# A change to a kernel

A Trainium2 kernel in raw Bass. Each change is traced through the code before it is run; then its result is given, and at the end why.

## The inputs

From the reference program:

~~~python
D_MODEL = 1024
BATCH = 1
SEQ = 256
DEPTH = 2
N_MIXERS = 2
N_A_LAYERS = (DEPTH + 1) // 2
N_B_LAYERS = DEPTH // 2
DA_HEADS = 8
DA_HEAD_DIM = 64
DA_V_DIM = 2 * DA_HEAD_DIM
Q_BLOCK = 128
REL_BUCKETS = 32
REL_MAX_EXACT = REL_BUCKETS // 2
REL_MAX_DIST = 128
SGU_CHUNK = 128
SGU_WIDTH = D_MODEL
SGU_GROUPS = 8
SGU_GROUP_DIM = SGU_WIDTH // SGU_GROUPS
D_FF = 2816
N_MOD = 9
EPS = 1e-6
NEG_INF = -1e30
NEG_INF_2 = -1e30
HG_HEADS = 8
HG_DK = 128
HG_DV = D_MODEL // HG_HEADS
HG_CHUNK = 64
NSA_HEADS = 16
NSA_KV = 4
NSA_GROUP = NSA_HEADS // NSA_KV
NSA_HD = D_MODEL // NSA_HEADS
CMP_LEN = 32
CMP_STRIDE = 16
SEL_LEN = 64
SEL_TOPK = 16
WINDOW = 512
Q_BLOCK_2 = 32
FORCED_SCORE = 1e4
CONV_W = 3
_drawn_inputs = setup_inputs
def setup_inputs(seed=0):
    out = dict(first_inputs(seed))
    for name, value in second_inputs(seed + 1).items():
        if name != "x":
            out[name + "_2"] = value
    return out
def setup_inputs(seed=0):
    import zlib
    import numpy as np
    out = dict(_drawn_inputs(seed))
    spreads = {}
    factors = {'attn_q_norm': 3.136,
     'attn_k_norm': 3.774,
     'attn_lq2': 7.289,
     'attn_lk2': 5.095,
     'sgu_ln_g': 3.271,
     'sgu_ln_b': 8.0,
     'norm_mix_2': 4.391,
     'norm_ffn_2': 6.942,
     'final_norm_2': 8.887,
     'hg_gnorm_2': 8.0,
     'nsa_cmp_pe_2': 35.663,
     'ffn_conv_b_2': 8.0}
    for name, (base, spread) in spreads.items():
        noise = np.random.default_rng([zlib.crc32(name.encode()), seed]).standard_normal(out[name].shape)
        drawn = base * np.exp(spread * noise) if base else spread * noise
        out[name] = __import__('jax').numpy.asarray(drawn.astype(out[name].dtype))
    for name, factor in factors.items():
        out[name] = (out[name] * factor).astype(out[name].dtype)
    return out
~~~

## The kernel

This version passes the check below. Parts that the changes do not touch are left out, as marked.

~~~python
import math
from contextlib import ExitStack
import numpy as np
import concourse.bass as bass
from concourse import mybir
F32 = mybir.dt.float32
F32R = mybir.dt.float32r
U32 = mybir.dt.uint32
I32 = mybir.dt.int32
ALU = mybir.AluOpType
ACT = mybir.ActivationFunctionType
AX = mybir.AxisListType.X
P = 128
SEQ = 256
NT = SEQ // P
D = 1024
KB = D // P
# ... lines 18 to 21 left out
RAW = 6
SPL = 3
WARM = 8
# ... lines 25 to 32 left out
NSA_HEADS = 16
NSA_KV = 4
NSA_HPG = NSA_HEADS // NSA_KV
NSA_HD = 64
CMP_LEN = 32
CMP_STRIDE = 16
NC = (SEQ - CMP_LEN) // CMP_STRIDE + 1
FAR = 1e32
FFN_SLABS = 3 * FI
PHASES = ["F0", "A", "F1", "F2", "G", "F3", "H", "C0", "N", "C1"]
SLABS_OF = {"A": 16, "G": 12, "H": 20, "N": 15}
BASE = {}
_n = 0
for _p in PHASES:
    BASE[_p] = _n
    _n += SLABS_OF.get(_p, FFN_SLABS)
FFNS = [p for p in PHASES if p[0] in "FC"]
V2 = 2 * N_MOD
MODS = {"F0": (0, 1, 2), "A": (3, 4, 5), "F1": (6, 7, 8), "F2": (9, 10, 11), "G": (12, 13, 14),
# ... lines 52 to 58 stand in the diff
        OPND[_p + "o"] = len(OPND)
# ... lines 60 to 67 left out
def build(nc, T, out):
    phases = PHASES
    nslabs = sum(SLABS_OF.get(p, FFN_SLABS) for p in phases)
    with ExitStack() as ctx:
        def sb(name, cols, dt=F32):
            return ctx.enter_context(nc.sbuf_tensor(name, [P, cols], dt))
        def sem(name):
            return ctx.enter_context(nc.semaphore(name))
# ... lines 76 to 79 left out
        ada_acc = sb("ada_acc", D)
# ... lines 81 to 98 left out
        def view(a, b):
            return work[:, a:b]
# ... lines 101 to 127 left out
        first_bias = small[:, 56:60]
        dacc = ctx.enter_context(nc.psum_tensor("dacc", [P, NT * D], F32))
        up = ctx.enter_context(nc.psum_tensor("up", [P, 2 * 512], F32))
        misc = ctx.enter_context(nc.psum_tensor("misc", [P, 2 * 512], F32))
        def bank(t, j):
            return t[:, j * 512:(j + 1) * 512]
# ... lines 134 to 154 left out
        S = {n: sem(n) for n in names}
        hi_done, lo_done, slab_used = S["hi_done"], S["lo_done"], S["slab_used"]
# ... lines 157 to 159 left out
            def link(ins):
                count[0] += 1
                ins.then_inc(s, 1)
                eng.wait_ge(s, count[0])
# ... lines 164 to 194 left out
            return T["ffn_w_up_2"][l][:, 0:DFF], T["ffn_w_up_2"][l][:, DFF:2 * DFF], T["ffn_w_down_2"][l]
# ... lines 196 to 202 stand in the diff
                n += KB
# ... lines 204 to 207 left out
        def x_before(norm):
            i = norm_list.index(norm)
            return x_count(phases[i - 1]) if i else KB
        def after(p):
            return BASE[p] + SLABS_OF.get(p, FFN_SLABS) + 1
        def normed_count(p):
            return KB * (phases.index(p) + 1)
# ... lines 215 to 221 stand in the diff
            o = (4 + int(p[1])) * P + 22 * w + 2 * i + j
# ... lines 223 to 226 left out
        gate_first, up_first = view(5120, 5632), view(5632, 6144)
        RW = SEQ + 2
# ... lines 229 to 235 left out
        qT = view(0, 2048)
# ... lines 237 to 258 left out
        ks_t, kw_t, kc_t, vc_t = (view(2048 + 512 * j, 2560 + 512 * j) for j in range(4))
        vs_sb, vw_sb = view(4096, 4608), view(4608, 5120)
        w1_sb = [view(5120 + 2048 * j, 7168 + 2048 * j) for j in range(2)]
        w2_sb = [view(9216 + 64 * j, 9280 + 64 * j) for j in range(2)]
        n_prob = [view(5120 + 768 * j, 5888 + 768 * j) for j in range(3)]
        n_pt = [view(7424 + 768 * j, 8192 + 768 * j) for j in range(2)]
        gates = view(9344, 9440)
        kc2 = view(9440, 9500)
        vc_sb = view(9504, 9760)
# ... lines 268 to 274 stand in the diff
        def col_slab(w, c0):
            v = w[:, c0:c0 + 256].rearrange("(k p) n -> p k n", p=P)
            return [(lambda t, a=a: t.rearrange("p (k n) -> p k n", k=KB)[:, 4 * a:4 * a + 4, :],
                     v[:, 4 * a:4 * a + 4, :]) for a in range(2)]
# ... lines 279 to 281 left out
        def mixer_slabs(p):
# ... lines 283 to 290 left out
            if p == "H":
                w = T["hg_w_in_2"][0]
                return ([col_slab(w, (1024 + 256 * m) % 2048) for m in range(8)]
                        + [row_slab(w[:, 2048:3072], m) for m in range(4)]
                        + [col_slab(w, 3072 + 256 * m) for m in range(4)]
# ... lines 296 to 302 stand in the diff
                    c0 = ((m // 2) * 2 * NSA_HPG + g * NSA_HPG + 2 * (m % 2)) * NSA_HD
# ... lines 304 to 310 stand in the diff
                for g in range(2):
                    r0 = ((m // 2) * 2 * NSA_HPG + g * NSA_HPG + 2 * (m % 2)) * NSA_HD
                    src.append((lambda t, g=g: t[g * 64:(g + 1) * 64, :].rearrange("p (b n) -> p b n", b=2),
                                wo[r0:r0 + P, :].rearrange("(b r) n -> r b n", b=2)))
# ... lines 315 to 321 stand in the diff
        PE_MIX, ACT_MIX, DVE_MIX = {}, {}, {}
        ab_banks = [bank(up, 0), bank(up, 1)] + [bank(dacc, j) for j in range(4)]
        sgu_banks = [bank(up, 0), bank(up, 1), bank(dacc, 0), bank(dacc, 1)]
        last_banks = [bank(up, 0), bank(up, 1), bank(dacc, 0), bank(dacc, 1)]
        nsa_banks = [bank(up, 0), bank(up, 1), bank(misc, 0), bank(misc, 1)] + [bank(dacc, j) for j in range(4)]
# ... lines 327 to 340 left out
        def act_head_squares(act, inst, first, src):
            for j in range(src.shape[1] // P):
# ... lines 343 to 345 left out
                o = 512 + (n % 4) * P
# ... lines 347 to 353 stand in the diff
                if m == 0:
                    pe.wait_ge(S["mod_done"], left_vector("A") + 1)
                if m >= 2:
                    pe.wait_ge(S["rs_done"], m - 1)
                pe.matmul(bank(misc, m % 2), pair_ones[:, :], sq_sb[m % 2], start=True, stop=True).then_inc(S["ss_done"], 1)
# ... lines 359 to 417 left out
        def act_attention(act, link, split_hi, split_hi_next, head_norm, gain_root_row):
# ... lines 419 to 441 left out
            def exps(h):
                act.wait_ge(S["maxed"], h + 1)
                for j, (o, n) in enumerate(((0, SEQ), (3 * P, SEQ), (SEQ, P), (3 * P + SEQ, P))):
                    s = prob[h % 3][:, o:o + n]
                    last = act.activation(s, s, ACT.Exp, bias=nmax[:, 4 * (h % 3) + j:4 * (h % 3) + j + 1],
                                          accum_out=sums[:, 4 * (h % 3) + j:4 * (h % 3) + j + 1])
                    last.then_inc(S["expd"], 1)
            def probs_back(h):
                act.wait_ge(S["turned_p"], h + 1)
                act.copy(attn[h % 3], bank(dacc, h % 2)[:, 0:3 * P]).then_inc(S["p_done"], 1)
            def result(h):
                act.wait_ge(S["pv_done"], h + 1)
                act_head_squares(act, 0, 2 * h, bank(dacc, 2 + h % 2)[:, 0:SEQ])
                act.copy(qT[:, h * SEQ:(h + 1) * SEQ], bank(dacc, 2 + h % 2)[:, 0:SEQ]).then_inc(S["o_done"], 1)
# ... lines 456 to 462 left out
            head_norm(0, head_gain)
# ... lines 464 to 470 stand in the diff
                a = lam_in[:, P * i:P * i + 64]
# ... lines 472 to 476 left out
            def scale_qk(m):
                dve.wait_ge(S["rs_done"], m + 1)
                link(dve.reciprocal(rs_sb[m % 2], rs_sb[m % 2]))
                dst = (qT, kT)[m // 4][:, (m % 4) * 512:(m % 4 + 1) * 512]
# ... lines 481 to 527 left out
            for m in range(1, 3):
                split_lo(b + 12 + m + 2)
# ... lines 530 to 536 stand in the diff
                row_product(b + m, operand_stat(m), m == 0, m == 3, normed_count("G") - KB + 2 * m + 2)
# ... lines 538 to 542 left out
            pe.wait_ge(S["mod_done"], left_vector("G") + 1)
# ... lines 544 to 563 left out
        def act_gating(act, link, split_hi, split_hi_next, head_norm, gain_root_row):
            b = BASE["G"]
            for m in range(9):
# ... lines 567 to 572 left out
                if m == 6:
                    act.wait_ge(S["ln_stats"], 1)
                    var = bn_out.rearrange("p (t s) -> p t s", s=2)[:, :, 1]
                    act.activation(var, var, ACT.Sqrt, bias=eps_col).then_inc(S["ln_sqrt"], 1)
                if m >= 5:
                    act.wait_ge(slab_used, b + m)
                    act.activation(qT[:, (m - 5) * 512:(m - 4) * 512], sgu_banks[m - 5],
                                   ACT.Gelu).then_inc(S["gelu_done"], 1)
            for c in range(4):
                act.wait_ge(S["gated"], c + 1)
                act.copy(operand_hi[:, c * 512:(c + 1) * 512], qT[:, c * 512:(c + 1) * 512]).then_inc(S["gated_hi"], 1)
# ... lines 584 to 590 stand in the diff
                for h in range(2):
                    link(dve.bn_stats(bn[:, 6 * h:6 * h + 6], vg_sb[:, t * D + 512 * h:t * D + 512 * (h + 1)]))
# ... lines 593 to 647 left out
        def hgrn_pool_levels(pool):
            for n in range(4 * len(LEVELS)):
                a, w, m, f = level_halves(n)
                o = slice(a * 512, (a + 1) * 512)
                for h, t in ((0, kT), (1, qT)):
                    pool.wait_ge(S["level_exp"], 2 * n + h + 1)
# ... lines 654 to 660 stand in the diff
                if m >= 6:
# ... lines 662 to 726 left out
        def act_hgrn(act, link, split_hi, split_hi_next, head_norm, gain_root_row):
# ... lines 728 to 764 left out
            for n in range(4 * len(LEVELS)):
# ... lines 766 to 769 left out
                src = f(b_sb[:, a * 512:(a + 1) * 512], 1) if m == P else f(t, 1)
# ... lines 771 to 779 left out
            head_norm(1, cols[:, 2 * P + 97:2 * P + 98])
# ... lines 781 to 787 stand in the diff
            link(dve.tensor_tensor(lb_tmp[:, 0:8], l0, lb_tmp[:, 16:24], ALU.subtract))
# ... lines 789 to 887 left out
        def nsa_head(n):
            bb, f = n // 2, n % 2
# ... lines 890 to 894 left out
# ... lines 895 to 901 stand in the diff
# ... lines 902 to 911 left out
            for n in range(NSA_HEADS):
                bb, f, _, _, slope = nsa_head(n)
                link(pool.tensor_scalar(cb[:, f, :, bb, :], cd, -slope, None, ALU.mult))
            link(pool.memset(late_row, 1.0))
# ... lines 916 to 962 stand in the diff
            def scores(n):
                bb, f, p, _, _ = nsa_head(n)
                r = slice(64 * f, 64 * f + 64)
                if n >= 2:
                    pe.wait_ge(S["nb_done"], n - 1)
# ... lines 968 to 974 stand in the diff
# ... lines 975 to 988 left out
            def values(n):
# ... lines 990 to 994 left out
                pe.matmul(o, vc_sb[0:NC, p * P:(p + 1) * P], c_pt[n % 2][0:NC, :], start=True, stop=False,
                          skip_group_check=True)
                for br, v in enumerate((vs_sb, vw_sb)):
                    pt = n_pt[n % 2][:, br * 3 * P:(br + 1) * 3 * P]
                    pe.matmul(o, v[:, p * P:(p + 1) * P], pt[:, 0:SEQ], start=False, stop=False, skip_group_check=True)
# ... lines 1000 to 1042 stand in the diff
                    s = n_prob[n % 3][:, o:o + w]
                    i = 4 * (n % 3) + j
                    act.activation(s, s, ACT.Exp, bias=n_nmax[:, i:i + 1],
                                   accum_out=n_sums[:, i:i + 1]).then_inc(S["nexp_done"], 1)
            def probs_back(n):
                act.wait_ge(S["npt_pe"], n + 1)
                if n >= 2:
                    act.wait_ge(S["npv_pe"], n - 1)
                act.copy(n_pt[n % 2], dacc[:, 0:768])
                act.copy(c_pt[n % 2][0:NC, :], dacc[0:NC, 768:1024]).then_inc(S["npt_done"], 1)
            def result(n):
                bb, f, _, _, _ = nsa_head(n)
                r = slice(64 * f, 64 * f + 64)
                act.wait_ge(S["npv_pe"], n + 1)
                act.copy(qT[r, bb * SEQ:(bb + 1) * SEQ],
                         bank(dacc, 2 + n % 2)[r, 0:SEQ]).then_inc(S["no_done"], 1)
                if n % 4 == 3:
# ... lines 1060 to 1078 stand in the diff
                w = windows[q].rearrange("p (l f b n) -> p l f b n", f=2, b=2, n=NC)
                o = 3 * P + a * CMP_LEN + q * CMP_STRIDE
                dve.wait_ge(S["nk_done"], a + 1)
                if a:
                    dve.wait_ge(S["hid_pe"], q + 1)
                for f in range(2):
                    r = slice(64 * f, 64 * f + 64)
                    for blk in range(2):
                        ins = dve.tensor_tensor(w[r, :, f, blk, :], src[r, blk, q:q + NC, :].rearrange("p n s -> p s n"),
# ... lines 1088 to 1118 stand in the diff
                    for t in range(NT):
                        c = c_sum[:, (f * NT + t) * KB:(f * NT + t + 1) * KB].rearrange("p (g h) -> p g h", g=2)
# ... lines 1121 to 1126 left out
            def bias_and_max(n):
# ... lines 1128 to 1134 left out
                early = pr[:, 512:768].rearrange("p (r k) -> p r k", r=2)
# ... lines 1136 to 1142 stand in the diff
                dve.tensor_reduce(m[:, 2:4], late, AX, ALU.max, negate=True).then_inc(S["nmax_done"], 1)
            def scale(n):
# ... lines 1145 to 1157 left out
            def operand_rest(c):
                o = slice(c * 512, (c + 1) * 512)
# ... lines 1160 to 1165 stand in the diff
                if n == 0:
# ... lines 1167 to 1177 stand in the diff
            return view(8192, 9216) if v == 1 else ada_acc
# ... lines 1179 to 1187 left out
        def ada_load(eng, v, k, it=0, source=None):
# ... lines 1189 to 1199 left out
        def _(sp):
# ... lines 1201 to 1252 left out
            for i, name in enumerate(("attn_lq1", "attn_lk1", "attn_lq2", "attn_lk2")):
                sp.dma_start(lam_in[:, 64 * i:64 * i + 64], T[name].to_broadcast([P, 64])).then_inc(S["lam_in"], 16)
            sp.dma_start(rel_tab[0:HEADS, :], T["rel_bias"].rearrange("b h -> h b"),
# ... lines 1256 to 1261 stand in the diff
                        sp.dma_start(dst, bass.AP(tensor=rel_dram.tensor, offset=rel_dram.offset + o,
                                                  ap=[[HEADS * REL_W - 1, P], [REL_W, HEADS], [1, n]])).then_inc(S["rel_in"], 16)
                if p == "G":
                    sp.dma_start(ws_raw.rearrange("p (g s) -> p g s", g=8),
                                 T["sgu_w_s"][0].rearrange("g t s -> t g s")).then_inc(S["ws_in"], 16)
                    sp.dma_start(bs_row[0:1, :], T["sgu_b_s"][0:1].rearrange("a g t -> a (g t)")).then_inc(S["bs_in"], 16)
                    for dst, src in ((ln_g_row, T["sgu_ln_g"]), (ln_b_row, T["sgu_ln_b"])):
                        sp.dma_start(dst, src.to_broadcast([P, D])).then_inc(S["bs_in"], 16)
                if p == "N":
                    for a in range(2):
                        for g in range(2):
                            sp.dma_start(w1_sb[a][64 * g:64 * g + 64, :].rearrange("p (l f) -> p l f", f=64),
                                         T["nsa_cmp_w1_2"][0][a].rearrange("(l d) f -> d l f", d=64)).then_inc(S["w1_in"], 16)
                        sp.dma_start(w2_sb[a][0:64, :], T["nsa_cmp_w2_2"][0][a]).then_inc(S["w1_in"], 16)
            for p in phases:
                if p in FFNS:
                    ffn(p)
# ... lines 1279 to 1285 stand in the diff
                sp.wait_ge(hi_done, nslabs + 1)
            for t in range(NT):
                sp.wait_ge(S["out_scaled"], 2 * t + 2)
                sp.dma_start(out[0, t * P:(t + 1) * P, :], out_rows[:, t * D:(t + 1) * D]).then_inc(S["stored"], 16)
            sp.wait_ge(S["stored"], 32)
        @block.gpsimd
        def _(pool):
# ... lines 1293 to 1329 left out
            for p in phases:
# ... lines 1331 to 1335 left out
                if p in FFNS:
                    if p in FIRST_VEC:
# ... lines 1338 to 1343 stand in the diff
                            for k in range(KB):
                                ada_load(pool, v + 1, k, it, w[u // n][k * P:(k + 1) * P, bass.ds(it * D + (u % n) * D, D)])
# ... lines 1346 to 1362 left out
        def _(pe):
            def slab_ready(s, it=0):
                pe.wait_ge(lo_done, s + 1 + RAW * it)
# ... lines 1366 to 1369 left out
            def col_product(s, dst, first_of=None):
                if first_of is not None:
                    first_product(s, dst, first_of)
                    return
                sl = (slab(hi, s, SPL), slab(lo, s, SPL))
                for k in range(KB):
                    for b in range(2):
                        last = three(dst[:, b * SEQ:(b + 1) * SEQ], [t[:, k * SEQ + b * P:k * SEQ + (b + 1) * P] for t in sl],
                                     [op_k(t, k) for t in (operand_hi, operand_lo)], k == 0 and b == 0, k == KB - 1)
                last.then_inc(slab_used, 1)
# ... lines 1380 to 1432 left out
            def token_product(s, dst, c0, w):
                for t in range(NT):
                    for k in range(KB):
                        last = three(dst[:, t * w:(t + 1) * w],
                                     [op_k(o, k)[:, t * P:(t + 1) * P] for o in (operand_hi, operand_lo)],
                                     [slab(o, s, SPL)[:, k * SEQ + c0:k * SEQ + c0 + w] for o in (hi, lo)],
                                     k == 0, k == KB - 1)
                last.then_inc(slab_used, 1)
# ... lines 1441 to 1459 left out
            def ada_sum(v, it=0):
                pe.wait_ge(S["ada_step"], KB * (v + 1) + KB * it)
                if v >= 1:
                    pe.wait_ge(S["mod_done"], v + it)
                for k in range(KB):
                    last = pe.matmul(bank(misc, 1)[:, k:k + 1], acc_of(v)[:, k * P:(k + 1) * P], ones[:, 0:1],
                                     start=True, stop=True, skip_group_check=True)
                last.then_inc(S["ada_summed"], 1)
            def keep_warm(o, n):
                for _ in range(n):
                    pe.matmul(o[:, 0:P], ones[:, :], ident[:, :], start=True, stop=True, skip_group_check=True)
# ... lines 1471 to 1500 left out
            def ffn(p):
# ... lines 1502 to 1523 left out
                if p in raw_first:
                    pe.wait_ge(S["up_scaled"], raw_first.index(p) + 1)
                down(0, start=True)
                ups(2)
                down(1)
# ... lines 1529 to 1539 stand in the diff
            pe.transpose(bank(misc, 0)[:, 0:2 * KB], c_rows[0:2 * KB, :], ident[0:2 * KB, 0:2 * KB]).then_inc(S["c_psum"], 1)
# ... lines 1541 to 1556 left out
            spread(misc[:, SEQ:2 * SEQ], rstd).then_inc(S["spread"], 1)
            ada_sum(1)
            for p in phases:
                if p != phases[0] and p not in raw_first:
                    norm(p)
                if p in FFNS:
# ... lines 1563 to 1569 stand in the diff
                    last = pe.transpose(last_banks[2 * t + k // 4][:, (k % 4) * P:(k % 4 + 1) * P],
# ... lines 1571 to 1574 left out
        def _(act):
            link = chain(act, S["act_chain"])
            def split_hi(s, it=0):
                if s >= nslabs:
                    return
                act.wait_ge(raw_full[s % RAW], 32 * (s // RAW + 1) + 32 * it)
                if s >= SPL:
                    act.wait_ge(slab_used, s - SPL + 1 + RAW * it)
                for take, put in split_views(s):
                    last = act.copy(put(slab(hi, s, SPL)), take(slab(raw, s, RAW)))
                last.then_inc(hi_done, 1)
# ... lines 1586 to 1633 left out
            def ffn(p):
                b = BASE[p]
                conv = p[0] == "C"
                def first_silu():
# ... lines 1638 to 1642 left out
                    for j in range(2):
# ... lines 1644 to 1649 left out
                        act.activation(gate_first[:, o], gate_first[:, o], ACT.Identity,
# ... lines 1651 to 1657 stand in the diff
                    u = count_up(p, i)
                    act.wait_ge(slab_used, s + 1 + RAW * it)
                    if u:
                        act.wait_ge(S["prod_done"], u + 2 * it)
                    if not conv:
                        act.activation(silu_sb, bank(up, 0), ACT.Silu).then_inc(S["silu_done"], 1)
# ... lines 1664 to 1676 left out
                def iteration(i, it=0, ahead=False):
                    a = b + 3 * i - 1
                    if not ahead:
                        split_hi(a + 2, it)
                    silu(a, i, it)
                    split_hi(a + 3, it)
                    conv_silu(i, it)
                    split_hi(a + 4, it)
                    hidden_hi(i, it)
# ... lines 1686 to 1725 left out
        def _(dve):
            link = chain(dve, S["dve_chain"])
            def split_lo(s, it=0):
                if s >= nslabs:
                    return
                dve.wait_ge(hi_done, s + 1 + RAW * it)
                for take, put in split_views(s):
                    last = dve.tensor_tensor(put(slab(lo, s, SPL)), take(slab(raw, s, RAW)),
                                             put(slab(hi, s, SPL)).bitcast(F32), ALU.subtract)
                last.then_inc(lo_done, 1)
# ... lines 1736 to 1768 left out
            def mod_vector(v, it=0):
                dve.wait_ge(S["ada_summed"], v + 1 + it)
                if isinstance(it, int):
                    o, b = modcol[:, v * KB:(v + 1) * KB], cols[:, v * KB:(v + 1) * KB]
                else:
                    o, b = modcol[:, bass.ds(it * KB + v * KB, KB)], cols[:, bass.ds(it * KB + v * KB, KB)]
                dve.tensor_tensor(o, bank(misc, 1)[:, 0:KB], b, ALU.add).then_inc(S["mod_done"], 1)
# ... lines 1776 to 1813 left out
            def first_scaled(p, m):
                row = rstd_row[:, :].unsqueeze(1).to_broadcast([P, 2, SEQ])
                dve.wait_ge(slab_used, BASE[p] + m + 1)
                dve.tensor_copy(first_bias[:, 2 * m:2 * m + 2], first_banks(m, SEQ, 1).rearrange("p b n -> p (b n)"))
                dve.tensor_tensor((gate_first, up_first)[m].rearrange("p (b n) -> p b n", b=2), first_banks(m, 0, SEQ), row,
                                  ALU.mult).then_inc(S[("gate_scaled", "up_scaled")[m]], 1)
# ... lines 1820 to 1827 left out
                dve.scalar_tensor_tensor(block, block, gain, gain_row[:, :], ALU.mult, ALU.mult).then_inc(S["x_done"], 1)
# ... lines 1829 to 1876 left out
            def ffn(p):
# ... lines 1878 to 1947 left out
                iteration(2, 0, v, 4, (2, 1, 1))
# ... lines 1949 to 1960 stand in the diff
                link(dve.reciprocal(head_ms, head_ms))
# ... lines 1962 to 2000 left out
            for p in phases:
                norm(p)
# ... lines 2003 to 2009 stand in the diff
# ... lines 2010 to 2023 left out
~~~

## The check

Each version is built for the chip and then run in the instruction-level simulator with its race detector on. The run must end, and the outputs must be finite and agree with the reference within bounds. A version can fail by a data race, a semaphore race, a deadlock, NaN or inf, wrong values, a read of memory that it has not written, or a refusal by the build. The simulator fills memory that was never written with NaN and refuses most reads of bytes that still belong to an earlier tile.

## Change 1, to the kernel above

~~~diff
--- before.py
+++ after.py
@@ -52,7 +52,7 @@
         "F3": (15, 16, 17), "H": (V2, V2 + 1, V2 + 2), "C0": (V2 + 3, V2 + 4, V2 + 5),
         "N": (V2 + 6, V2 + 7, V2 + 8), "C1": (V2 + 9, V2 + 10, V2 + 11)}
 NV = V2 + 2 * N_MOD_2
-FIRST_VEC = {"F0": 2, "A": 7, "F1": 8, "F2": 13, "F3": 18, "H": 23, "C0": 24, "N": 29}
+FIRST_VEC = {"F0": 2, "A": 7, "F1": 8, "F2": 13, "F3": 18, "H": 23, "C0": 24, "C1": 29}
 OPND = {}
 for _p in PHASES:
     if _p in SLABS_OF:
@@ -196,7 +196,8 @@
         OUT_COL = {"F1": 2 * P + 100, "F3": 2 * P + 108}
         norm_list = phases + ["last"]
         gained = [phases[i + 1] for i, p in enumerate(phases) if p in OUT_COL]
-        raw_first = [p for p in FFNS if p != phases[0]]
+        raw_first = [p for p in phases[1:] if p in FFNS or p == "N"]
+        five_vectors = [p for p in FFNS if p in FIRST_VEC and p != phases[-1]]
         def x_count(p):
             n = KB
             for q in phases:
@@ -215,7 +216,7 @@
         def left_vector(p):
             i = phases.index(p)
             q = phases[i - 1] if i else None
-            return FIRST_VEC[q] + 4 if q in FFNS and q in FIRST_VEC else None
+            return FIRST_VEC[q] + 4 if q in five_vectors else None
         def count_up(p, i):
             return FFNS.index(p) * FI + i
         def tap(p, w, i, j, it=0):
@@ -268,7 +269,7 @@
         hid = [view(9760 + 60 * j, 9820 + 60 * j) for j in range(2)]
         dist = view(9888, 10272)
         cbias = view(10272, 10752)
-        windows = [view(10752, 11712), ada_acc[:, 0:960]]
+        windows = [view(10752, 11712), view(4096, 5056)]
         c_prob = view(10752, 11232)
         c_pt = [view(11232 + 256 * j, 11488 + 256 * j) for j in range(2)]
         n_small = view(11712, 11988)
@@ -296,7 +297,7 @@
                         + [row_slab(T["hg_w_out_2"][0], m) for m in range(4)])
             w = T["nsa_w_in_2"][0]
             wo = T["nsa_w_out_2"][0]
-            res = [col_slab(w, D)]
+            res = [col_slab(w, D), col_slab(w, D + 256)]
             for m in range(4):
                 src = []
                 for g in range(2):
@@ -304,7 +305,7 @@
                     src.append((lambda t, g=g: t.rearrange("p (k n) -> p k n", k=KB)[:, :, g * P:(g + 1) * P],
                                 w[:, c0:c0 + P].rearrange("(k p) n -> p k n", p=P)))
                 res.append(src)
-            for c0 in (1280, 1536, 2048, 1792, 2304, 2608 - 256):
+            for c0 in (2608 - 256, 1536, 2048, 1792, 2304):
                 res.append(col_slab(w, c0))
             for m in range(4):
                 src = []
@@ -315,7 +316,7 @@
                 res.append(src)
             return res
         def split_views(s):
-            if not BASE["N"] < s <= BASE["N"] + 4:
+            if not BASE["N"] + 2 <= s < BASE["N"] + 6:
                 return [(lambda t: t, lambda t: t)]
             return [(lambda t, c=c: t.rearrange("p (k g n) -> p k g n", k=KB, g=2)[:, :, :, c * 64:(c + 1) * 64],
                      lambda t, c=c: t.rearrange("p (k c g n) -> p k c g n", k=KB, c=2, g=2)[:, :, c]) for c in range(2)]
@@ -347,7 +348,7 @@
                 act.activation(ada_acc[:, o:o + P], src[:, j * P:(j + 1) * P], ACT.Square,
                                accum_out=head_ms[:, first + j:first + j + 1]).then_inc(S["hn_sq"], 1)
         def pe_attention(pe, slab_ready, col_product, row_product, down_product, operand_stat, operand_mov, ada_sum, token_product,
-                    gain_sum):
+                    gain_sum, raw_products, keep_warm):
             b = BASE["A"]
             def square_sum(m):
                 pe.wait_ge(S["sq_done"], m + 1)
@@ -464,7 +465,8 @@
             for m in range(1, 3):
                 split_hi(b + 12 + m + 2)
             split_hi_next("A")
-        def dve_attention(dve, link, split_lo, ada_tile, mod_vector, residual, gain_reciprocal, gain_update, head_norm):
+        def dve_attention(dve, link, split_lo, ada_tile, mod_vector, residual, gain_reciprocal, gain_update, head_norm,
+                     first_scaled):
             b = BASE["A"]
             dve.wait_ge(S["lam_in"], 64)
             for i in range(2):
@@ -530,7 +532,7 @@
             residual("A")
         PE_MIX["A"], ACT_MIX["A"], DVE_MIX["A"] = pe_attention, act_attention, dve_attention
         def pe_gating(pe, slab_ready, col_product, row_product, down_product, operand_stat, operand_mov, ada_sum, token_product,
-                    gain_sum):
+                    gain_sum, raw_products, keep_warm):
             b = BASE["G"]
             for m in range(4):
                 slab_ready(b + m)
@@ -584,7 +586,8 @@
             for m in range(1, 3):
                 split_hi(b + 8 + m + 2)
             split_hi_next("G")
-        def dve_gating(dve, link, split_lo, ada_tile, mod_vector, residual, gain_reciprocal, gain_update, head_norm):
+        def dve_gating(dve, link, split_lo, ada_tile, mod_vector, residual, gain_reciprocal, gain_update, head_norm,
+                     first_scaled):
             b = BASE["G"]
             def statistics(t):
                 dve.wait_ge(S["gelu_done"], 1 + t)
@@ -654,7 +657,7 @@
                     pool.tensor_tensor(f(wlev[n % 4], h), f(wlev[n % 4], h), f(t[:, o], h),
                                        ALU.mult).then_inc(S["level_w"], 1)
         def pe_hgrn(pe, slab_ready, col_product, row_product, down_product, operand_stat, operand_mov, ada_sum, token_product,
-                    gain_sum):
+                    gain_sum, raw_products, keep_warm):
             b = BASE["H"]
             for m in range(8):
                 slab_ready(b + m)
@@ -781,7 +784,8 @@
             for m in range(3):
                 split_hi(b + 16 + m + 2)
             split_hi_next("H")
-        def dve_hgrn(dve, link, split_lo, ada_tile, mod_vector, residual, gain_reciprocal, gain_update, head_norm):
+        def dve_hgrn(dve, link, split_lo, ada_tile, mod_vector, residual, gain_reciprocal, gain_update, head_norm,
+                     first_scaled):
             b = BASE["H"]
             l0, l1 = cols[:, 2 * P + 80:2 * P + 88], cols[:, 2 * P + 88:2 * P + 96]
             link(dve.tensor_tensor(lb_tmp[:, 16:24], l0, l1, ALU.max))
@@ -895,7 +899,7 @@
         c_dist = n_small[:, 104:104 + NT * NC]
         c_prob4 = c_prob.rearrange("p (f t b n) -> p f t b n", f=2, t=NT, n=NC)
         def nsa_pool_tables(pool, link):
-            pool.wait_ge(S["x_done"], x_before("N"))
+            pool.wait_ge(slab_used, BASE["N"] + 2)
             for o, n, base in ((0, SEQ, P), (SEQ, P, 0)):
                 d = dist[:, o:o + n]
                 link(pool.iota(d, pattern=[[-1, n]], base=base, channel_multiplier=1,
@@ -916,47 +920,31 @@
             pool.affine_select(out=late_row, in_=late_row, compare_op=ALU.is_ge, fill=0.0, base=-(CMP_LEN - 1),
                                pattern=[[0, 1]], channel_multiplier=1).then_inc(S["dist_done"], 1)
         def pe_nsa(pe, slab_ready, col_product, row_product, down_product, operand_stat, operand_mov, ada_sum, token_product,
-                    gain_sum):
+                    gain_sum, raw_products, keep_warm):
             b = BASE["N"]
-            for m in range(11):
+            def column(m, dst):
                 slab_ready(b + m)
-                if m == 3:
-                    pe.wait_ge(S["mod_done"], left_vector("N") + 1)
-                if m < 8:
-                    col_product(b + m, nsa_banks[m - 1 if 1 <= m <= 4 else max(m, 4)], "N" if m == 0 else None)
-                else:
-                    pe.wait_ge(S["nq_done"], m - 7)
-                    token_product(b + m, nsa_banks[m - 8], *((0, SEQ) if m < 10 else (SEQ - 3 * NSA_HEADS, 3 * NSA_HEADS)))
-            pe.wait_ge(S["nq_done"], 4)
-            ada_sum(29)
-            pe.wait_ge(S["w1_in"], 96)
-            pe.wait_ge(S["nv_done"], 2)
-            for a in range(2):
+                col_product(b + m, dst, "N" if m == 2 else None)
+            def tokens(m, dst, c0, w):
+                slab_ready(b + m)
+                token_product(b + m, dst, c0, w)
+            def hidden(a):
                 for q in range(2):
                     pe.wait_ge(S["windows_done"], 2 * a + q + 1)
                     for l in range(CMP_STRIDE):
                         w = (q * CMP_STRIDE + l) * 64
-                        last = pe.matmul(bank(up, a)[0:64, 0:NSA_KV * NC], w1_sb[a][:, w:w + 64],
+                        last = pe.matmul(bank(dacc, 1 + a)[0:64, 0:NSA_KV * NC], w1_sb[a][:, w:w + 64],
                                          windows[q][:, l * NSA_KV * NC:(l + 1) * NSA_KV * NC],
                                          start=(q == 0 and l == 0), stop=(q == 1 and l == CMP_STRIDE - 1),
                                          skip_group_check=True)
                     last.then_inc(S["hid_pe"], 1)
-            pe.wait_ge(S["hid_act"], 1)
-            pe.wait_ge(S["nk_done"], 4)
-            pe.matmul(bank(dacc, 2)[0:64, 0:NSA_KV * NC], w2_sb[0][0:64, :], hid[0][0:64, :], start=True,
-                      stop=True).then_inc(S["kc_pe"], 1)
-            pe.wait_ge(S["hid_act"], 2)
-            for g in range(NSA_KV):
-                last = pe.matmul(bank(dacc, 3)[0:NC, g * 64:(g + 1) * 64], hid[1][0:64, g * NC:(g + 1) * NC],
-                                 w2_sb[1][0:64, :], start=True, stop=True, skip_group_check=True)
-            last.then_inc(S["kc_pe"], 1)
             def compressed_scores():
                 pe.wait_ge(S["kc_done"], 1)
                 for t in range(NT):
                     for bb in range(KB):
                         o = (t * KB + bb) * 2 * NC
                         p = bb // NSA_HPG
-                        last = pe.matmul(bank(dacc, 0)[:, o:o + 2 * NC], qT[:, bb * SEQ + t * P:bb * SEQ + (t + 1) * P],
+                        last = pe.matmul(bank(misc, 0)[:, o:o + 2 * NC], qT[:, bb * SEQ + t * P:bb * SEQ + (t + 1) * P],
                                          kc2[:, p * 2 * NC:(p + 1) * 2 * NC], start=True, stop=True,
                                          skip_group_check=True)
                 last.then_inc(S["cs_done"], 1)
@@ -968,7 +956,7 @@
                 q = qT[r, bb * SEQ:(bb + 1) * SEQ]
                 k = work[r, 2048:3072].rearrange("p (r b s) -> p r b s", r=2, b=2)[:, :, p, :]
                 pe.matmul(bank(up, n % 2), q[:, P:SEQ], k, start=True, stop=True, skip_group_check=True)
-                pe.matmul(bank(misc, n % 2)[:, 0:SEQ], q[:, 0:P], k[:, :, 0:P], start=True, stop=True,
+                pe.matmul(bank(misc, (n + 1) % 2)[:, 0:SEQ], q[:, 0:P], k[:, :, 0:P], start=True, stop=True,
                           skip_group_check=True).then_inc(S["nqk_pe"], 1)
             def turn_probs(n):
                 bb, f, _, _, _ = nsa_head(n)
@@ -1000,43 +988,98 @@
                     last = pe.matmul(o[:, P:SEQ], v[:, SEQ + p * P:SEQ + (p + 1) * P], pt[:, SEQ:3 * P], start=False,
                                      stop=(br == 1), skip_group_check=True)
                 last.then_inc(S["npv_pe"], 1)
+            raw_products("N")
+            column(2, bank(up, 0))
+            column(3, bank(up, 1))
+            column(4, bank(misc, 0))
+            pe.wait_ge(S["up_scaled"], raw_first.index("N") + 1)
+            pe.wait_ge(S["w1_in"], 96)
+            hidden(0)
+            pe.wait_ge(S["mod_done"], left_vector("N") + 1)
+            column(5, bank(misc, 1))
+            tokens(6, bank(dacc, 0), SEQ - 3 * NSA_HEADS, 3 * NSA_HEADS)
+            pe.wait_ge(S["hid_act"], 1)
+            pe.matmul(bank(dacc, 3)[0:64, 0:NSA_KV * NC], w2_sb[0][0:64, :], hid[0][0:64, :], start=True,
+                      stop=True).then_inc(S["kc_pe"], 1)
+            hidden(1)
+            pe.wait_ge(S["nq_done"], 1)
+            column(7, bank(up, 0))
+            pe.wait_ge(S["hid_act"], 2)
+            for g in range(NSA_KV):
+                last = pe.matmul(bank(dacc, 1)[0:NC, g * 64:(g + 1) * 64], hid[1][0:64, g * NC:(g + 1) * NC],
+                                 w2_sb[1][0:64, :], start=True, stop=True, skip_group_check=True)
+            last.then_inc(S["kc_pe"], 1)
+            pe.wait_ge(S["nq_done"], 4)
             compressed_scores()
+            column(8, bank(up, 1))
+            pe.wait_ge(S["nk_done"], 4)
+            scores(0)
+            tokens(9, bank(dacc, 3), 0, SEQ)
+            pe.wait_ge(S["cl_done"], 1)
+            scores(1)
+            tokens(10, bank(dacc, 2), 0, SEQ)
+            pe.wait_ge(S["ngate_done"], 1)
             pe.wait_ge(S["kc_done"], 2)
-            pe.wait_ge(S["ngate_done"], 1)
-            pe.wait_ge(S["mod_done"], 30)
-            for n in range(NSA_HEADS + 3):
+            for n in range(2, NSA_HEADS + 3):
                 if n < NSA_HEADS:
                     scores(n)
-                if 2 <= n < NSA_HEADS + 2:
+                if n < NSA_HEADS + 2:
                     turn_probs(n - 2)
+                else:
+                    pe.wait_ge(S["nb_done"], NSA_HEADS)
+                    keep_warm(bank(up, 0), WARM)
+                if n == 3:
+                    pe.wait_ge(S["nv_done"], 2)
                 if n >= 3:
                     values(n - 3)
             pe.wait_ge(S["no_done"], NSA_HEADS)
             pe_out("N", pe, slab_ready, down_product, operand_mov)
         def act_nsa(act, link, split_hi, split_hi_next, head_norm, gain_root_row):
             b = BASE["N"]
-            for m in range(12):
-                split_hi(b + m + 2)
-                if 2 <= m <= 5:
-                    act.activation(qT[:, (m - 2) * 512:(m - 1) * 512], nsa_banks[m - 2], ACT.Copy,
-                                   scale=float(NSA_HD) ** -0.5).then_inc(S["nq_done"], 1)
-                elif m == 1 or 6 <= m <= 8:
-                    act.copy((kc_t, vc_t, ks_t, kw_t)[max(m - 5, 0)], nsa_banks[max(m - 1, 4)]).then_inc(S["nk_done"], 1)
-                elif 9 <= m <= 10:
-                    act.copy((vs_sb, vw_sb)[m - 9], nsa_banks[m - 9]).then_inc(S["nv_done"], 1)
-            act.activation(gates, bank(misc, 0)[:, 0:NT * 3 * NSA_HEADS], ACT.Sigmoid).then_inc(S["ngate_done"], 1)
-            for a in range(2):
+            r = raw_first.index("N")
+            def hidden(a):
                 act.wait_ge(S["hid_pe"], 2 * a + 2)
                 act.activation(hid[a][0:64, :].rearrange("p (b f n) -> p f b n", f=2, n=NC),
-                               bank(up, a)[0:64, 0:NSA_KV * NC].rearrange("p (f b n) -> p f b n", f=2, n=NC),
+                               bank(dacc, 1 + a)[0:64, 0:NSA_KV * NC].rearrange("p (f b n) -> p f b n", f=2, n=NC),
                                ACT.Silu).then_inc(S["hid_act"], 1)
+            def queries(m):
+                act.wait_ge(slab_used, b + m + 3)
+                act.activation(qT[:, m * 512:(m + 1) * 512], (bank(up, 0), bank(up, 1), bank(misc, 0), bank(misc, 1))[m],
+                               ACT.Copy, scale=float(NSA_HD) ** -0.5).then_inc(S["nq_done"], 1)
+            split_hi(b + 4)
+            for a, (dst, src, done) in enumerate(((kc_t, gate_first, "gate_scaled"), (vc_t, up_first, "up_scaled"))):
+                act.wait_ge(S[done], r + 1)
+                for j in range(2):
+                    last = act.activation(dst[:, j * SEQ:(j + 1) * SEQ], src[:, j * SEQ:(j + 1) * SEQ], ACT.Identity,
+                                          bias=first_bias[:, 2 * a + j:2 * a + j + 1])
+                last.then_inc(S["nk_done"], 1)
+            split_hi(b + 5)
+            queries(0)
+            split_hi(b + 6)
+            queries(1)
+            split_hi(b + 7)
+            queries(2)
+            hidden(0)
+            split_hi(b + 8)
+            queries(3)
             act.wait_ge(S["kc_pe"], 1)
             for f in range(2):
                 last = act.copy(kc2[64 * f:64 * f + 64, :].rearrange("p (b f n) -> p f b n", f=2, n=NC)[:, f],
-                                bank(dacc, 2)[0:64, 0:NSA_KV * NC].rearrange("p (b f n) -> p f b n", f=2, n=NC)[:, f])
+                                bank(dacc, 3)[0:64, 0:NSA_KV * NC].rearrange("p (b f n) -> p f b n", f=2, n=NC)[:, f])
             last.then_inc(S["kc_done"], 1)
+            split_hi(b + 9)
+            hidden(1)
+            act.activation(gates, bank(dacc, 0)[:, 0:NT * 3 * NSA_HEADS], ACT.Sigmoid).then_inc(S["ngate_done"], 1)
+            act.wait_ge(slab_used, b + 8)
+            act.copy(ks_t, bank(up, 0)).then_inc(S["nk_done"], 1)
+            split_hi(b + 10)
             act.wait_ge(S["kc_pe"], 2)
-            act.copy(vc_sb[0:NC, :], bank(dacc, 3)[0:NC, 0:SEQ]).then_inc(S["kc_done"], 1)
+            act.copy(vc_sb[0:NC, :], bank(dacc, 1)[0:NC, 0:SEQ]).then_inc(S["kc_done"], 1)
+            act.wait_ge(S["cl_done"], 1)
+            act.activation(c_prob, c_prob, ACT.Exp).then_inc(S["cexp_done"], 1)
+            act.wait_ge(slab_used, b + 9)
+            act.copy(kw_t, bank(up, 1)).then_inc(S["nk_done"], 1)
+            split_hi(b + 11)
             def exps(n):
                 act.wait_ge(S["nmax_done"], n + 1)
                 for j, (o, w) in enumerate(((512, P), (512 + P, P), (0, SEQ), (SEQ, SEQ))):
@@ -1060,19 +1103,26 @@
                     o = slice(n // 4 * 512, (n // 4 + 1) * 512)
                     act.wait_ge(S["no_done"], n + 1)
                     act.copy(operand_hi[:, o], qT[:, o]).then_inc(S["no_hi"], 1)
-            act.wait_ge(S["cl_done"], 1)
-            act.activation(c_prob, c_prob, ACT.Exp).then_inc(S["cexp_done"], 1)
-            for n in range(NSA_HEADS + 3):
+            exps(0)
+            act.wait_ge(slab_used, b + 10)
+            act.copy(vs_sb, bank(dacc, 3)).then_inc(S["nv_done"], 1)
+            split_hi(b + 12)
+            exps(1)
+            act.wait_ge(slab_used, b + 11)
+            act.copy(vw_sb, bank(dacc, 2)).then_inc(S["nv_done"], 1)
+            split_hi(b + 13)
+            for n in range(2, NSA_HEADS + 3):
+                if n < NSA_HEADS + 2:
+                    probs_back(n - 2)
                 if n < NSA_HEADS:
                     exps(n)
-                if 2 <= n < NSA_HEADS + 2:
-                    probs_back(n - 2)
                 if n >= 3:
                     result(n - 3)
-            for m in range(1, 3):
-                split_hi(b + 11 + m + 2)
+            split_hi(b + 14)
+            split_hi(b + 15)
             split_hi_next("N")
-        def dve_nsa(dve, link, split_lo, ada_tile, mod_vector, residual, gain_reciprocal, gain_update, head_norm):
+        def dve_nsa(dve, link, split_lo, ada_tile, mod_vector, residual, gain_reciprocal, gain_update, head_norm,
+                     first_scaled):
             b = BASE["N"]
             def make_windows(a, q):
                 src = (kc_t, vc_t)[a].rearrange("p (b c s) -> p b c s", b=2, s=CMP_STRIDE)
@@ -1088,31 +1138,33 @@
                                                 cols[r, o:o + CMP_STRIDE].unsqueeze(2).to_broadcast([64, CMP_STRIDE, NC]),
                                                 ALU.add)
                 ins.then_inc(S["windows_done"], 1)
-            for m in range(11):
-                split_lo(b + m + 2)
-                if m < KB:
-                    ada_tile(29, m)
-                if m == KB:
-                    link(dve.memset(windows[0], 0.0))
-                    link(dve.memset(kc2, 0.0))
-                    make_windows(0, 0)
-            mod_vector(29)
-            link(dve.memset(windows[1], 0.0))
+            split_lo(b + 3)
+            first_scaled("N", 0)
+            first_scaled("N", 1)
+            split_lo(b + 4)
+            for t in (windows[0], windows[1], kc2):
+                link(dve.memset(t, 0.0))
+            make_windows(0, 0)
             make_windows(0, 1)
+            split_lo(b + 5)
+            split_lo(b + 6)
             make_windows(1, 0)
             make_windows(1, 1)
-            split_lo(b + 13)
+            split_lo(b + 7)
+            split_lo(b + 8)
+            split_lo(b + 9)
             dve.wait_ge(S["dist_done"], 1)
             dve.wait_ge(S["cs_done"], 1)
             rows = c_prob.rearrange("p (r n) -> p r n", n=NC)
             link(dve.tensor_tensor(c_prob.rearrange("p (f r n) -> p f r n", f=2, n=NC),
-                                   dacc[:, 0:2 * NT * KB * NC].rearrange("p (r f n) -> p f r n", f=2, n=NC),
+                                   misc[:, 0:2 * NT * KB * NC].rearrange("p (r f n) -> p f r n", f=2, n=NC),
                                    cbias.rearrange("p (f r n) -> p f r n", f=2, n=NC), ALU.add))
             link(dve.tensor_reduce(c_max, rows, AX, ALU.max))
             dve.tensor_tensor(rows, rows, c_max.unsqueeze(2).to_broadcast([P, 32, NC]),
                               ALU.subtract).then_inc(S["cl_done"], 1)
             def compressed_probs():
                 dve.wait_ge(S["cexp_done"], 1)
+                dve.wait_ge(S["ngate_done"], 1)
                 link(dve.tensor_reduce(c_sum, rows, AX, ALU.add))
                 link(dve.reciprocal(c_sum, c_sum))
                 for f in range(2):
@@ -1136,7 +1188,7 @@
                 link(dve.scalar_tensor_tensor(late, dist[:, 0:SEQ].unsqueeze(1).to_broadcast([P, 2, SEQ]), -slope,
                                               bank(up, n % 2).rearrange("p (r k) -> p r k", r=2), ALU.mult, ALU.add))
                 dve.scalar_tensor_tensor(early, dist[:, SEQ:3 * P].unsqueeze(1).to_broadcast([P, 2, P]), -slope,
-                                         bank(misc, n % 2)[:, 0:SEQ].rearrange("p (r k) -> p r k", r=2), ALU.mult,
+                                         bank(misc, (n + 1) % 2)[:, 0:SEQ].rearrange("p (r k) -> p r k", r=2), ALU.mult,
                                          ALU.add).then_inc(S["nb_done"], 1)
                 dve.wait_ge(S["nb_done"], n + 1)
                 link(dve.tensor_reduce(m[:, 0:2], early, AX, ALU.max, negate=True))
@@ -1160,6 +1212,7 @@
                 dve.wait_ge(S["no_hi"], c + 1)
                 dve.tensor_tensor(operand_lo[:, o], qT[:, o], operand_hi[:, o].bitcast(F32),
                                   ALU.subtract).then_inc(S["operand_ready"], 1)
+            split_lo(b + 10)
             for n in range(NSA_HEADS + 1):
                 if n < NSA_HEADS:
                     bias_and_max(n)
@@ -1167,11 +1220,13 @@
                     compressed_probs()
                 if n:
                     scale(n - 1)
+                if n in (0, 1, 3):
+                    split_lo(b + (11, 12, 0, 13)[n])
                 if n >= 8 and n % 4 == 0:
                     operand_rest(n // 4 - 2)
             operand_rest(3)
-            for m in range(1, 3):
-                split_lo(b + 11 + m + 2)
+            split_lo(b + 14)
+            split_lo(b + 15)
             residual("N")
         PE_MIX["N"], ACT_MIX["N"], DVE_MIX["N"] = pe_nsa, act_nsa, dve_nsa
         def acc_of(v):
@@ -1256,6 +1311,8 @@
                          allow_slow_non_contiguous=True).then_inc(S["rel_rows"], 16)
             def mixer_parameters(p):
                 sp.wait_ge(S["norm_lo"], normed_count(p))
+                if p == "N":
+                    sp.wait_ge(S["nk_done"], 2)
                 if p == "A":
                     sp.wait_ge(S["rel_out"], 32)
                     for o, n, dst in ((P - 1, SEQ, rel_bias[:, :, 0:SEQ]), (2 * P - 1, P, rel_bias[:, :, SEQ:3 * P])):
@@ -1279,7 +1336,7 @@
                     continue
                 for m, src in enumerate(mixer_slabs(p)):
                     load(BASE[p] + m, 0, src)
-                    if m == RAW - 1:
+                    if m == (RAW if p == "N" else RAW - 1):
                         mixer_parameters(p)
             if phases[-1] in FFNS:
                 load(nslabs, 0, down_src(phases[-1], FI - 1))
@@ -1338,6 +1395,8 @@
                         v = FIRST_VEC[p]
                         for k in range(ATILES, KB):
                             ada_load(pool, v, k)
+                        if p not in five_vectors:
+                            continue
                         w = T["ada_w"] if v + 1 < V2 else T["ada_w_2"]
                         u, n = (v + 1, N_MOD) if v + 1 < V2 else (v + 1 - V2, N_MOD_2)
                         with pool.Fori(0, (FI - 3) // 2) as it:
@@ -1529,11 +1588,11 @@
                 with pe.Fori(0, (FI - 3) // 2) as it:
                     for i in (3, 4):
                         ups(i, it)
-                        if v is not None and i == 3:
+                        if p in five_vectors and i == 3:
                             ada_sum(v, it)
                         down(i - 1, it)
                 if v is not None:
-                    ada_sum(v + 4)
+                    ada_sum(v + 4 if p in five_vectors else v)
                 down(FI - 1, stop=True)
             pe.wait_ge(S["c_in"], 32)
             pe.wait_ge(S["const_done"], 1)
@@ -1563,7 +1622,7 @@
                     ffn(p)
                 else:
                     PE_MIX[p](pe, slab_ready, col_product, row_product, down_product, operand_stat, operand_mov, ada_sum,
-                              token_product, gain_sum)
+                              token_product, gain_sum, raw_products, keep_warm)
             norm_sums("last", wide=False)
             for t in range(NT):
                 for k in range(KB):
@@ -1651,7 +1710,7 @@
                                        bias=first_bias[:, j:j + 1]).then_inc(S["gate_full"], 1)
                     for j in range(2 if conv else 0):
                         o = slice(j * SEQ, (j + 1) * SEQ)
-                        act.wait_ge(S["gate_full"], 2 * (n - raw_first.index("C0")) + 2)
+                        act.wait_ge(S["gate_full"], 2 * int(p[1]) + 2)
                         act.activation(silu_sb[:, o], gate_first[:, o], ACT.Identity, scale=tap(p, 2, 0, j),
                                        bias=tap(p, 3, 0, j)).then_inc(S["tap_a"], 1)
                 def silu(s, i, it=0):
@@ -1949,12 +2008,15 @@
                 if p in gained:
                     gain_reciprocal(p)
                 with dve.Fori(0, (FI - 3) // 2) as it:
-                    iteration(3, it, None if v is None else v + 1, 0, (0, 0, 3), summed=v)
+                    more = p in five_vectors
+                    iteration(3, it, v + 1 if more else None, 0, (0, 0, 3), summed=v if more else None)
                     if p in gained:
                         gain_update(p, 0, it)
-                    iteration(4, it, None if v is None else v + 1, 3, (2, 2, 1))
+                    iteration(4, it, v + 1 if more else None, 3, (2, 2, 1))
                     if p in gained:
                         gain_update(p, 1, it)
+                if v is not None and not more:
+                    mod_vector(v)
                 residual(p)
             def head_norm(inst, src, gain, gate=None):
                 dve.wait_ge(S["hn_root"], inst + 1)
@@ -2003,7 +2065,8 @@
                 if p in FFNS:
                     ffn(p)
                 else:
-                    DVE_MIX[p](dve, link, split_lo, ada_tile, mod_vector, residual, gain_reciprocal, gain_update, head_norm)
+                    DVE_MIX[p](dve, link, split_lo, ada_tile, mod_vector, residual, gain_reciprocal, gain_update, head_norm,
+                               first_scaled)
             norm("last")
 def kernel(**inputs):
     import numpy as _np
~~~

### Trace

1. Hunks in order.
- `FIRST_VEC`: vector 29 moves from N to C1.
- `raw_first` gains N, and `five_vectors` is new. `left_vector` now tests `five_vectors`.
- `windows[1]` moves from `ada_acc` to `view(4096, 5056)`.
- `mixer_slabs`: N's slabs are reordered, and `split_views` is shifted to match.
- Mixer signatures gain `raw_products`, `keep_warm` and `first_scaled`.
- `nsa_pool_tables` waits on `slab_used`.
- `pe_nsa`, `act_nsa` and `dve_nsa` are rewritten: banks up, misc and dacc; semaphores nq, nk, nv, kc, hid and others.
- SP: `mixer_parameters` for N runs after m == 6 and waits `nk_done` 2.
- Pool, PE and DVE `ffn`: C1 sums one vector only.
- The `gate_full` wait uses `int(p[1])`.

2. Slab order. m=0 is column 1024 and m=1 is 1280. m=2..5 are q, m=6 is 2352 (its last 48 columns are the gates), m=7 is 1536, m=8 is 2048, m=9 is 1792, m=10 is 2304, and m=11..14 are the output. The total is 2+4+5+4 = 15, as `SLABS_OF`. `split_views` covers b+2..b+5, which are the q slabs. `tokens(6, ..., SEQ - 3 * NSA_HEADS, 48)` takes columns 208..255 of 2352, which is 2560..2607. The sources stay the same.

3. `raw_first` indices: F1 0, F2 1, F3 2, C0 3, N 4, C1 5. `first_scaled` increments `gate_scaled` and `up_scaled` once per raw phase, so N waits for 5 and C1 for 6, both through the index. `gate_full` rises only in FFN code, and N does not touch it. The old expression would give C1 2*(5-3)+2 = 6; the new one gives 4, and C0 gives 2. The count closes.

4. Vector 29 in C1. `ada_sum(29)` waits `ada_step` >= 240 and `mod_done` >= 29. The loop gets `v + 1 if more else None`, so no vector 30 is read (NV = 18+12 = 30). DVE runs `mod_vector(29)` before `residual`, which is the user of MODS C1's third entry. The PE sums before `down(FI-1)`. Both sides have one sum and one add. The first ATILES loads stand in omitted lines. `left_vector("N")` is 24+4 = 28, so the wait is `mod_done` >= 29, made before `column(5, bank(misc, 1))`, the bank that the sum used.

5. Where do the raw products land? `first_banks` is left out. The FFN waits `up_scaled` before `down(0, start=True)`, and N waits `up_scaled` before its first dacc write after the raw products, `hidden(0)`. This is consistent with dacc, but the printed lines do not prove it. Each `first_scaled` waits `BASE[p] + m + 1`, slabs b and b+1, as reordered. The `hi` splits through b+3 and `lo` through b+2 must come from C0's tail and from omitted lines; that cannot be checked here.

6. `gate_first` and `up_first` (5120..6144) lie under `w1_sb` (5120..9216). Could the w1 DMA overwrite them too early? SP waits `nk_done` 2, and ACT raises that when its second Identity copy has finished. SP stands after load b+6, which needs raw slot 0 free (slab b split); that is met before the products, so SP does not block a slab the wait needs. Slabs b..b+5 are loaded already, and column 4 needs only b+4. `w1_in` is 2*(2+1)*16 = 96, equal to the PE wait.

7. Order of waits, opening part.
- ACT: split b+4 (`slab_used` b+2), two copies, b+5 (b+3), queries 0, b+6, queries 1, b+7, queries 2, hidden 0.
- DVE: lo b+3, scaled twice, lo b+4, memsets, windows (0,0) on `nk_done` 1, windows (0,1), lo b+5, lo b+6, then windows (1,q) on `hid_pe` 1 and 2.
- PE: columns 2, 3 and 4, then hidden(0) on `windows_done` 2, column 5 with lo b+5, tokens 6 with lo b+6, the kc product on `hid_act` 1, and hidden(1) on 3 and 4.

Every producer stands before its waiter's blocker. No cycle appears.

8. Middle part. PE column 7 needs `nq_done` 1, and `compressed_scores` needs 4 and `kc_done` 1. ACT's kc2 copy follows queries 3. ACT's split b+9 needs `slab_used` b+7 (tokens 6). The DVE lo splits b+7, b+8 and b+9 follow, then `cs_done`, and it raises `cl_done`. ACT waits `cl_done` only after ks, b+10 and vc_sb; the PE's `cs_done` precedes column 8. ACT's kw copy makes `nk_done` 4, which `scores(0)` awaits. DVE's lo b+10 then serves tokens 10. Loop trips n=0, 1 and 3 split lo b+11, b+12 and b+13; ACT's hi for them sits after kw, after `exps(0)` and after `exps(1)`, each ahead of what DVE needs next. b+14 waits `slab_used` b+12, made by `pe_out`.

9. Main loop. At n=2 ACT now takes `probs_back(0)` before `exps(2)`. The PE does scores(2) (`nb_done` 1), then turn_probs(0), which needs scale(0). DVE does that at its trip 1, fed by `exps(0)`, already issued. Trip 9 has the same one-step lag: turn_probs(7) needs scale(7), fed by exps(7), issued two trips earlier. At n=18 the PE waits `nb_done` 16 and warms up0, whose last reader was head 14. No block.

10. PSUM banks. The Trainium skill's PSUM page states that two engines on one bank and quadrant collide, so each reuse matters.
- up0: q0, then ks after `nq_done` 1, then scores(0) after `nk_done` 4.
- up1: q1, then kw after 4, then scores(1) after `nk_done` 4.
- misc0: q2, then compressed scores after `nq_done` 4, then scores(1) after `cl_done`, DVE having read it by then.
- misc1: q3, then scores(0).
- dacc0: gates, then turn_probs after `ngate_done`.
- dacc1: hidden 0, then vc after `hid_act` 2, then turn_probs after `kc_done` 2.
- dacc2: hidden 1, then vw after `hid_act` 2, then values(0) after `nv_done` 2.
- dacc3: kc, then vs after `kc_done` 1, then values(1).

The swap to `(n + 1) % 2` is made in both the writer and the reader.

11. SBUF. `windows[1]` 4096..5056 lies under vs_sb and vw_sb. ACT writes vs_sb after `slab_used` b+10; the TensorE page states that matmuls complete in program order, so hidden(1) has read the windows. c_prob over `windows[0]` is written after `cs_done`, also behind hidden(1). n_prob over w1 follows `nqk_pe`. hid[1] ends at 9880, below dist at 9888. kc2's memset precedes windows (0,0), hence ACT's copy by way of `hid_pe`, `hid_act` and `kc_pe`. The early memset of 4096..5056 follows `slab_used` b+2, so C0's products are finished; norm scratch there is in omitted lines.

12. Pool tables wait `slab_used` b+2, which raw products of x reach after the old `x_done` point. DVE still waits `dist_done`. This is later than before, and nothing before `cs_done` needs the tables.

13. Weighing. No fault was found in the printed lines. The riskiest new access is the w1 DMA over `gate_first` and `up_first`, closed by `sp.wait_ge(S["nk_done"], 2)`; next is the raw product banks, guarded by the `up_scaled` wait. The remaining doubt lies in omitted norm and `raw_products` lines serving a mixer. The forecast is a pass.

Verdict before the run: it passes the check (chance of passing: 77 in 100).

### Result

The version passed the check. It also gave the right result on a Trainium2 chip.

## Why change 1 passed

A near version deadlocked:

~~~text
DeadlockException: Deadlock detected!
simulate(): machine quiescent with 30 timeline(s) still parked — deadlock:
  core 0 I-10177: parked on SemWait { wait: SyncWait { sync_type: semaphore, id: 123, ant_name: Some("lo_done"), wait_mode: sem_ge_imm, wait_value: Some(229), wait_reg: None }, receive_overhead_ns: 12 }
  core 0 I-12805: parked on SemWait { wait: SyncWait { sync_type: semaphore, id: 160, ant_name: Some("x_done"), wait_mode: sem_ge_imm, wait_value: Some(91), wait_reg: None }, receive_overhead_ns: 8 }
[cut]
~~~

From that version to this one:

~~~diff
--- before.py
+++ after.py
@@ -1120,4 +1120,5 @@
                     result(n - 3)
             split_hi(b + 14)
+            split_hi(b + 15)
             split_hi_next("N")
         def dve_nsa(dve, link, split_lo, ada_tile, mod_vector, residual, gain_reciprocal, gain_update, head_norm,
@@ -1226,4 +1227,5 @@
             operand_rest(3)
             split_lo(b + 14)
+            split_lo(b + 15)
             residual("N")
         PE_MIX["N"], ACT_MIX["N"], DVE_MIX["N"] = pe_nsa, act_nsa, dve_nsa
~~~

N holds 15 slabs, so `b + 15` is already C1's first slab, but N's mixer must still split it: `after(p)` is `BASE[p] + SLABS_OF.get(p, FFN_SLABS) + 1`, one slab further, and the body of `split_hi_next` is left out. The old tail loops `range(1, 3)` with `b + 11 + m + 2` covered `b + 14` and `b + 15`. The change unrolls those loops, which makes the last slab easy to lose. `split_hi(b + 15)` and `split_lo(b + 15)` keep it.

The near version lacks exactly these two lines. Its parked wait is `lo_done` at 229. `slab_ready(s)` waits for `s + 1`, so the slab is 228. With FI = 11 (inferred from `22 * w + 2 * i + j`; its definition is left out), the printed bases give N 213 and C1 228 = 213 + 15. One increment short, the PE likely waits there for ever.

The rule comes from the code and the message: each slab needs one hi and one lo split before `slab_ready` can pass.

The trace in hindsight. The forecast was right, but the tail hand-off was not tested: step 8 traces splits only through `b+14`, and no step asks who splits `b + 15`, which the near version shows to be decisive. Step 2 counted 15 slabs without drawing that consequence.

Step 6 is false in "needs raw slot 0 free (slab b split)": with N at 213 and RAW = 6, slabs b and b+6 share slot 3. The slab named is right, so the conclusion stands.

Steps 4, 5, 11 and 12 and the doubt in 13 leaned on left-out lines: ATILES loads, `first_banks`, `raw_products` and norm. The simulator pass settles those for this program in the checker, and the given chip run produced the right result.

To carry over. When a loop of prefetch splits is unrolled or renumbered, list every slab index up to the one that the next phase's helper starts from, on both the hi and lo side, including the next phase's first slab.
